# A change to a kernel

A Trainium2 kernel in raw Bass. Each change is traced through the code before it is run; then its result is given, and at the end why.

## The inputs

From the reference program:

~~~python
D_MODEL = 1024
BATCH = 1
SEQ = 256
DEPTH = 2
CHUNK = 64
Q_BLOCK = 128
CONV_WIDTH = 1024
CONV_GROUPS = 16
CONV_K = 3
MLA_HEADS = 16
QK_NOPE = 64
QK_ROPE = 32
V_DIM = 64
Q_LORA = 256
KV_LORA = 128
ROPE_THETA = 10000.0
N_BRANCH = 2
D_FF_DENSE = 2816
N_EXPERTS = 8
TOP_K = 2
D_FF_EXPERT = 1792
N_DENSE = (DEPTH + 1) // 2
N_MOE = DEPTH // 2
EPS = 1e-6
IN_SIZES = (CONV_WIDTH, CONV_WIDTH, CONV_WIDTH, Q_LORA, KV_LORA + QK_ROPE, N_BRANCH * D_MODEL)
IN_COLS = sum(IN_SIZES)
kernel_name = "hybrid_shortconv_mla_moe_trunk"
_drawn_inputs = setup_inputs
def setup_inputs(seed: int = 0) -> dict:
    key = jax.random.key(seed)
    ks = jax.random.split(key, 32)
    def nrm(k, shape, fan_in):
        return jax.random.normal(k, shape, jnp.float32) * (fan_in ** -0.5)
    def gain(k, shape):
        return 1.0 + 0.05 * jax.random.normal(k, shape, jnp.float32)
    x = jax.random.normal(ks[0], (BATCH, SEQ, D_MODEL), jnp.float32)
    offset = jax.random.randint(ks[1], (BATCH,), 0, 64, dtype=jnp.int32) * CHUNK
    positions = offset[:, None] + jnp.arange(SEQ, dtype=jnp.int32)[None, :]
    H = MLA_HEADS
    return {
        "x": x,
        "positions": positions,
        "norm_mix": gain(ks[2], (DEPTH, D_MODEL)),
        "w_in": nrm(ks[3], (DEPTH, D_MODEL, IN_COLS), D_MODEL),
        "b_gate": 0.02 * jax.random.normal(ks[4], (DEPTH, N_BRANCH * D_MODEL), jnp.float32),
        "conv_w": nrm(ks[5], (DEPTH, CONV_K, 1, CONV_WIDTH), CONV_K),
        "w_conv_out": nrm(ks[6], (DEPTH, CONV_WIDTH, D_MODEL), CONV_WIDTH),
        "norm_q": gain(ks[7], (DEPTH, Q_LORA)),
        "norm_kv": gain(ks[8], (DEPTH, KV_LORA)),
        "w_uq": nrm(ks[9], (DEPTH, Q_LORA, H * (QK_NOPE + QK_ROPE)), Q_LORA),
        "w_ukv": nrm(ks[10], (DEPTH, KV_LORA, H * (QK_NOPE + V_DIM)), KV_LORA),
        "w_attn_out": nrm(ks[11], (DEPTH, H * V_DIM, D_MODEL), H * V_DIM),
        "w_mix_out": nrm(ks[12], (DEPTH, D_MODEL, D_MODEL), D_MODEL),
        "norm_ffn": gain(ks[13], (DEPTH, D_MODEL)),
        "dense_w_gate": nrm(ks[14], (N_DENSE, D_MODEL, D_FF_DENSE), D_MODEL),
        "dense_w_up": nrm(ks[15], (N_DENSE, D_MODEL, D_FF_DENSE), D_MODEL),
        "dense_w_down": nrm(ks[16], (N_DENSE, D_FF_DENSE, D_MODEL), D_FF_DENSE),
        "router_w": nrm(ks[17], (N_MOE, D_MODEL, N_EXPERTS), D_MODEL),
        "moe_w_gate": nrm(ks[18], (N_MOE, N_EXPERTS, D_MODEL, D_FF_EXPERT), D_MODEL),
        "moe_w_up": nrm(ks[19], (N_MOE, N_EXPERTS, D_MODEL, D_FF_EXPERT), D_MODEL),
        "moe_w_down": nrm(ks[20], (N_MOE, N_EXPERTS, D_FF_EXPERT, D_MODEL), D_FF_EXPERT),
        "norm_final": gain(ks[21], (D_MODEL,)),
    }
def setup_inputs(seed=0):
    import zlib
    import numpy as np
    out = dict(_drawn_inputs(seed))
    spreads = {}
    factors = {'norm_q': 2.828, 'norm_kv': 3.466}
    for name, (base, spread) in spreads.items():
        noise = np.random.default_rng([zlib.crc32(name.encode()), seed]).standard_normal(out[name].shape)
        drawn = base * np.exp(spread * noise) if base else spread * noise
        out[name] = __import__('jax').numpy.asarray(drawn.astype(out[name].dtype))
    for name, factor in factors.items():
        out[name] = (out[name] * factor).astype(out[name].dtype)
    return out
~~~

## The kernel

This version passes the check below. Parts that the changes do not touch are left out, as marked.

~~~python
from contextlib import ExitStack
import concourse.bass as bass
import numpy as np
from concourse import mybir
F32 = mybir.dt.float32
F32R = mybir.dt.float32r
I32 = mybir.dt.int32
U32 = mybir.dt.uint32
ACT = mybir.ActivationFunctionType
ALU = mybir.AluOpType
AX = mybir.AxisListType.X
ds = bass.ds
P = 128
D = 1024
KC = D // P
S = 256
NT = S // P
DEPTH = 2
CHUNK = 64
CONV_K = 3
HEADS, NOPE, ROPE, VD = 16, 64, 32, 64
QK = NOPE + ROPE
RH = ROPE // 2
Q_LORA, KV_LORA = 256, 128
LAT = Q_LORA + KV_LORA + ROPE
LC = (Q_LORA + KV_LORA) // P
# ... lines 27 to 31 left out
NB = 512
HB = 256
HC = HB // P
SLOT = 2048
ROW = 2048
G_CHUNKS = ((0, 3), (3, 3), (6, 2))
COL_B, COL_C, COL_U, COL_LAT, COL_G = 0, D, 2 * D, 3 * D, 3 * D + LAT
BLK_LAT, BLK_CU, BLK_B, BLK_GATE0, BLK_UQ, BLK_UKV, BLK_CONV, BLK_GATE, BLK_CONV1, BLK_ATT, BLK_MIX, MIXER = (
    0, 1, 5, 7, 8, 9, 10, 11, 14, 15, 17, 19)
DENSE = F_DENSE // HB
MIX = (0, MIXER + DENSE)
FFN = (MIXER, 2 * MIXER + DENSE)
SLAB_SIZES = tuple(n * NB for _, n in G_CHUNKS)
LAT_SIZES = tuple(n * LAT for _, n in G_CHUNKS)
UQ_SIZES = (2 * NB,) * 3
UKV_SIZES = (2 * NB, NB, NB)
# ... lines 48 to 50 left out
def weight_slot(block, j):
    if isinstance(block, int) and (block >= MIX[1] or (block, j) == (MIX[1] - 1, 2)):
        return (j + 1) % 3
    return j
# ... lines 55 to 71 stand in the diff
GATE_CHUNKS = [0, 2, 3, 4, 6, 7, 8]
GATE_CHUNKS_LAST = [0, 2, 3, 4, 5, 6, 8]
HALF = F_EXPERT // 2
# ... lines 75 to 80 left out
GRANULES = [(r, k, n) for r in range(ROUNDS) for k in range(STEPS + 1) for n in range(GU_N + HK)
# ... lines 82 to 128 left out
def build_trunk(nc, x, positions, norm_mix, w_in, b_gate, conv_w, w_conv_out, norm_q, norm_kv, w_uq, w_ukv,
# ... lines 130 to 132 left out
    with ctx:
        sizeof = 4
        at = [(nc.sbuf_base + 31) // 32 * 32]
        def place(name, shape, dt=F32):
            t = nc.alloc_sbuf_tensor_at(name, shape, dt, offset=at[0])
            at[0] += (int(np.prod(shape[1:])) * sizeof + 31) // 32 * 32
            return t
        def regions(*groups):
            start, end, got = at[0], at[0], []
            for group in groups:
                at[0] = start
                got += [place(*t) for t in group]
                end = max(end, at[0])
            at[0] = end
            return got
        def sem(name):
            return ctx.enter_context(nc.semaphore(name))
        ident = place("ident", [P, P])
        cos = place("cos", [P, NT, RH])
        sin = place("sin", [P, NT, RH])
        COL_LAT_GAIN, COL_NORM = DEPTH * CONV_K * KC, DEPTH * (CONV_K * KC + LC)
# ... lines 154 to 169 left out
        raw, _, h_hi, h_lo = regions(
            [("raw", [P, 2, 3, SLOT])],
            [("raw_pad", [P, H_SLOTS[0], SLOT_W]), ("h_hi", [P, NT, D], F32R), ("h_lo", [P, NT, D], F32R)])
        w_hi = place("w_hi", [P, 3, SLOT], F32R)
        w_lo = place("w_lo", [P, 3, SLOT], F32R)
# ... lines 175 to 178 left out
        mixed, y_hi, y_lo = regions(
            [("mixed", [P, NT, D])],
            [("y_hi", [P, D], F32R), ("y_lo", [P, D], F32R)])
        gates, xn_hi, xn_lo, weighted_sum, hg = regions(
# ... lines 183 to 198 stand in the diff
             ("fold", [P, HALF], F32R),
             ("sel", [P, NT, 2 * P], F32R),
             ("selT", [P, 2, 2, S], F32R),
# ... lines 202 to 205 left out
             ("gate_sorted", [P, NT, EXPERTS]), ("slot_gate", [P, 2, 2])],
            [("early_pad", [P, 3, NT, D]), ("ang", [P, 4, NT, RH]), ("turns", [P, 4, NT, RH]), ("rowc", [NCOL, P]), ("row0", [KC, P]),
             ("pos_i", [P, NT], I32), ("posf", [P, NT]), ("freq", [P, RH])])
# ... lines 209 to 217 stand in the diff
        raw_slot = raw[:, :, :, :].rearrange("p a j (u n) -> p (a j u) n", n=SLOT_W)
        acc = proj[:, 1, :, :].rearrange("p t (c s) -> p (t c) s", s=S)
        hT = mixed[:, :, :].rearrange("p t (c s) -> p (t c) s", s=S)
        s_buf = mixed[:, 1, NB:NB + 3 * P]
# ... lines 222 to 228 stand in the diff
        y_of = ((y_hi, y_lo), (y1_hi, y1_lo))
        hT_small = [b[:, :].rearrange("p (c x s) -> p c x s", x=2, s=SMALL) for b in (hT_hi_buf, hT_lo_buf)]
# ... lines 231 to 237 stand in the diff
        raw_in = [sem(f"raw_in{j}") for j in range(3)]
        hi_made = [sem(f"hi_made{j}") for j in range(3)]
        lo_made = [sem(f"lo_made{j}") for j in range(3)]
        used = [sem(f"used{j}") for j in range(3)]
        h_in = [sem(f"h_in{u}") for u in range(2)]
        rows_in, gain_in, bias_in, router_in, pos_in = (sem(n) for n in (
            "rows_in", "gain_in", "bias_in", "router_in", "pos_in"))
        ident_made, consts_made, cols_tr, cols_made = (sem(n) for n in ("ident_made", "consts_made", "cols_tr", "cols_made"))
        row0_in, gain0_tr, gain0_made, first_hi, first_lo = (sem(n) for n in (
            "row0_in", "gain0_tr", "gain0_made", "first_hi", "first_lo"))
        first_in = [sem(f"first_in{c}") for c in range(KC)]
        first_tr, first_aT_hi, first_aT_lo = (sem(n) for n in ("first_tr", "first_aT_hi", "first_aT_lo"))
        sq_act, sq_dve, rstd_made = (sem(n) for n in ("sq_act", "sq_dve", "rstd_made"))
        tr_made, tr_hi, tr_lo = (sem(n) for n in ("tr_made", "tr_hi", "tr_lo"))
        out_made, act_out, dve_out = sem("out_made"), [sem("act_out0"), sem("act_out1")], [sem("dve_out0"), sem("dve_out1")]
        lat_squared, lat_rstd_made, lat_scaled, lat_tr, lat_hi, lat_lo = (sem(n) for n in (
            "lat_squared", "lat_rstd_made", "lat_scaled", "lat_tr", "lat_hi", "lat_lo"))
# ... lines 255 to 264 stand in the diff
        xn_hi_made, xn_lo_made, chosen_made, ranks_made, iota_made, flag_made, sel_made, x_hi_tr, x_lo_tr, x_hi_in, x_lo_in, selT_tr, selT_in, y_hi_made, y_lo_made, back_made = (
            sem(n) for n in ("xn_hi_made", "xn_lo_made", "chosen_made", "ranks_made", "iota_made", "flag_made", "sel_made", "x_hi_tr", "x_lo_tr",
                             "x_hi_in", "x_lo_in", "selT_tr", "selT_in", "y_hi_made", "y_lo_made", "back_made"))
        e_raw_in = [sem(f"e_raw_in{s}") for s in range(RAW_SLOTS)]
        e_hi_made, e_lo_made, e_used, e_silu_made, e_hid_made, e_hid_tr, e_hT_hi_made, e_hT_lo_made = (sem(n) for n in (
            "e_hi_made", "e_lo_made", "e_used", "e_silu_made", "e_hid_made", "e_hid_tr", "e_hT_hi_made", "e_hT_lo_made"))
        logits_made, lmax_made, lexp_made, rw_scaled, hT_act, hT_dve, ones_made, angle_made, sines_made = (sem(n) for n in (
            "logits_made", "lmax_made", "lexp_made", "rw_scaled", "hT_act", "hT_dve", "ones_made", "angle_made", "sines_made"))
        weighed, squared, var_made, weighted, scaled_act, scaled_dve, h_hi_made, h_lo_made, first_columns, order_made, gates_made, gate_tr, gate_in, e_fold_made, e_folded = (sem(n) for n in (
# ... lines 274 to 298 left out
        def tap_col(L, n, c):
            at_col = (L * CONV_K + n) * KC + c
            return cols[:, at_col:at_col + 1]
        def latent_gain_col(L, c):
            at_col = COL_LAT_GAIN + (2 * L + c if c < 2 else 2 * DEPTH + L)
# ... lines 304 to 306 left out
        def norm_gain_col(N, c):
            if N == 0:
                return gain0[:, c:c + 1]
            at_col = COL_NORM + (N % 2 * DEPTH + N // 2) * KC + c
            return cols[:, at_col:at_col + 1]
        def wait_out(eng, L, pair, t):
            if t == 0:
                eng.wait_ge(out_made, OUTS * L + 1 + pair + 1 - (2 if pair >= PAIR_CONV else 0))
            else:
                b, j = ((BLK_CU + pair, 2) if pair < PAIR_UQ else (BLK_UQ, pair - PAIR_UQ) if pair < PAIR_UKV else
                        (BLK_CONV + pair - PAIR_CONV, 2))
                eng.wait_ge(used[j], MIX[L] + b + 1)
        def kinds_apart(t):
            return t.rearrange("p (h x d) -> p x h d", x=2, d=VD)
        def kinds_first(t):
            return t.rearrange("p (x h d) -> p x h d", x=2, d=VD)
        def keys_bank(n):
# ... lines 324 to 329 stand in the diff
            if pair >= 2:
                wait_read(eng, L, pair - 2, t)
# ... lines 332 to 379 left out
        block = ctx.enter_context(nc.Block())
        @block.sync
        def _(sp):
            loaded_reg = sp.alloc_register("loaded")
            def load(b, j, first, parts, settled=False):
                at_span_start = isinstance(b, int) and b == first
                before = {FFN[0]: MIX[0], MIX[1]: FFN[0], FFN[1]: MIX[1]}.get(first) if at_span_start else first
                loaded = raw_value(b - 1, j, before) if settled or b >= 1 else None
                if not isinstance(b, int):
                    sp.reg_mov(loaded_reg, loaded)
                    loaded = sp.snap(loaded_reg)
                if settled or b >= 2:
                    sp.wait_ge(lo_made[j], b - 1)
                if settled or b >= 1:
                    sp.wait_ge(raw_in[j], loaded)
                for dst, src in parts:
                    sp.dma_start(dst, src).then_inc(raw_in[j], 16)
            def slot(b, j, n, width):
                return raw[:, b % 2, j, 0:n * width].rearrange("p (c n) -> p c n", n=width)
# ... lines 399 to 401 left out
            def chunks(w):
                return w.rearrange("(c p) n -> p c n", p=P)
# ... lines 404 to 420 left out
            for L in range(DEPTH):
                B = MIX[L]
                w_in_c = chunks(w_in[L])
                if L == 0:
                    for c, j, at_c in FIRST[2:]:
                        if c == 4:
                            input_half(1)
                        sp.dma_start(raw[:, 0, j, at_c * LAT:(at_c + 1) * LAT], w_in_c[:, c, COL_LAT:COL_LAT + LAT]).then_inc(
# ... lines 429 to 431 left out
                for s, col in enumerate((COL_C, COL_C + NB, COL_U, COL_U + NB, COL_B, COL_B + NB)):
                    slab(B + BLK_CU + s, B, w_in_c, col)
# ... lines 434 to 440 stand in the diff
                slab(B + BLK_CONV, B, chunks(w_conv_out[L]), 0)
                for g in range(1, 4):
# ... lines 443 to 450 left out
                else:
                    def expert_loads(r):
# ... lines 453 to 455 left out
                        for i in range(PER_ROUND * r, PER_ROUND * (r + 1)):
                            _, k, n = GRANULES[i]
# ... lines 458 to 486 left out
        def _(pool):
            links = [0]
            def link(ins):
                links[0] += 1
                ins.then_inc(pool_link, 1)
                pool.wait_ge(pool_link, links[0])
# ... lines 493 to 515 left out
            for L in range(DEPTH):
# ... lines 517 to 526 left out
                if L == 0:
                    pool.wait_ge(out_made, 3)
                    for t in range(NT):
# ... lines 530 to 538 stand in the diff
                    pool.iota(iota_i[:, :], pattern=[[1, ROUNDS * P]], base=1, channel_multiplier=0).then_inc(iota_made, 1)
                    link(pool.memset(ones[:, :], 1.0))
                    pool.affine_select(out=tri[:, :], in_=ones[:, :], compare_op=ALU.is_ge, fill=0.0, base=0,
# ... lines 542 to 554 left out
        def _(act):
            def hi(b, j, n, first, settled=False, by_kind=False):
                act.wait_ge(raw_in[j], raw_value(b, j, first))
                if settled or b >= 1:
                    reader, value = free_after(b, j) if isinstance(b, int) else (j, b)
                    act.wait_ge(used[reader], value)
                dst, src = w_hi[:, weight_slot(b, j), 0:n], raw[:, b % 2, j, 0:n]
                if by_kind:
                    dst, src = kinds_first(dst), kinds_apart(src)
                act.activation(dst, src, ACT.Copy).then_inc(hi_made[j], 1)
            def his(L, b):
                first = MIX[L] if b < MIXER else FFN[L]
# ... lines 567 to 583 left out
            def first_hi_of(b, first, part):
                cols_of = (slice(0, NB), slice(NB, SLAB_SIZES[0]))[part]
                act.wait_ge(raw_in[0], raw_value(b, 0, first))
                reader, value = free_after(b, 0)
                act.wait_ge(used[reader], value)
                act.activation(w_hi[:, weight_slot(b, 0), cols_of], raw[:, b % 2, 0, cols_of], ACT.Copy).then_inc((chunk_hi, hi_made[0])[part], 1)
            def values_in(L, c):
                act.wait_ge(used[2 * c], MIX[L] + BLK_UKV + 1)
# ... lines 592 to 600 stand in the diff
                    act.activation(dst(t), bank[2 * (pair % 2) + t][:, :], ACT.Copy,
                                   scale=rstd[2 * L][:, t:t + 1] if pair < PAIR_UQ else 1.0).then_inc(act_out[t], 1)
            def mixer(L):
# ... lines 604 to 649 left out
                for p in range(6):
# ... lines 651 to 664 left out
                    if p == 4:
                        for n in range(4):
                            act.wait_ge(z_tr, 4 * L + n + 1)
                            act.activation(zT[:, 2 * n:2 * n + 2, :], bank[B_T + n][:, :].rearrange("p (c s) -> p c s", s=S),
                                           ACT.Copy).then_inc(z_in, 1)
                hi(B + BLK_GATE0, 2, SLAB_SIZES[2], B)
                hi(B + BLK_UQ, 0, UQ_SIZES[0], B)
                for n in range(4):
                    act.wait_ge(prod_made, 4 * L + n + 1)
# ... lines 674 to 683 stand in the diff
                for j in (1, 2):
                    hi(B + BLK_CONV, j, SLAB_SIZES[j], B)
                values_in(L, 1)
# ... lines 687 to 693 stand in the diff
                    act.wait_ge(p_tr, HEADS * L + n - 1)
                    if n >= 4:
                        act.wait_ge(o_made, head_pairs(L, n // 2 - 1))
                    act.activation(pT[n % 2], bank[B_PT][:, 0:3 * P], ACT.Copy).then_inc(p_in, 1)
                def attended_hi(banks):
                    act.wait_ge(used[2], B + BLK_GATE + 3)
                    for n in banks:
# ... lines 701 to 711 stand in the diff
                        act.wait_ge(max_made, 2 * (HEADS * L + n))
                        if n >= 2:
                            act.wait_ge(p_tr, HEADS * L + n - 1)
                        act.activation(p_buf[:, 0:P], s_buf[:, 0:P], ACT.Exp, bias=neg_max[:, 0:1], scale=-1.0,
                                       accum_out=row_sum[:, 0:1]).then_inc(p_made, 1)
                        act.activation(p_buf[:, P:3 * P], s_buf[:, P:3 * P], ACT.Exp, bias=neg_max[:, 1:2], scale=-1.0,
                                       accum_out=row_sum[:, 1:2]).then_inc(p_made, 1)
# ... lines 719 to 877 left out
            def experts(r):
# ... lines 879 to 914 left out
                for i in range(PER_ROUND * r, PER_ROUND * (r + 1), 2):
                    for x in (i, i + 1):
# ... lines 917 to 922 left out
                        _, k, n = GRANULES[x]
# ... lines 924 to 942 left out
        def _(dve):
            links = [0]
            def link(*ins):
                for i in ins:
                    links[0] += 1
                    i.then_inc(dve_link, 1)
                dve.wait_ge(dve_link, links[0])
            def lo(b, j, n, by_kind=False):
                s = weight_slot(b, j)
                dve.wait_ge(hi_made[j], b + 1)
                dst, src, high = w_lo[:, s, 0:n], raw[:, b % 2, j, 0:n], w_hi[:, s, 0:n].bitcast(F32)
                if by_kind:
                    dst, src, high = kinds_first(dst), kinds_apart(src), kinds_first(high)
                dve.tensor_tensor(dst, src, high, ALU.subtract).then_inc(lo_made[j], 1)
            def first_lo_of(b, turn, part):
                cols_of = (slice(0, NB), slice(NB, SLAB_SIZES[0]))[part]
                dve.wait_ge((chunk_hi, hi_made[0])[part], (turn, b + 1)[part])
                s = weight_slot(b, 0)
# ... lines 961 to 969 stand in the diff
            def square_tile(N):
                wait_residual(dve, N)
# ... lines 972 to 1006 left out
            def heads_of(t, d):
                return t.rearrange("p (h d) -> p h d", d=d)
# ... lines 1009 to 1037 left out
            def mixer(L):
# ... lines 1039 to 1091 left out
                for p in range(6):
# ... lines 1093 to 1097 left out
                    if p == 1:
                        for c in range(LC):
                            dve.wait_ge(lat_hi, LC * L + (2 if c < 2 else 3))
                            dve.scalar_tensor_tensor(out=lT_lo[:, c, :], in0=bank[B_LT + c // 2][:, c % 2 * S:(c % 2 + 1) * S],
                                                     scalar=latent_gain_col(L, c),
# ... lines 1103 to 1109 stand in the diff
                            dve.tensor_tensor(proj[:, 0, t, :], proj[:, 0, t, :], proj[:, 1, t, :], ALU.mult).then_inc(z_made, 1)
                    if p == 4:
                        dve.wait_ge(z_in, 4 * L + 4)
# ... lines 1113 to 1122 left out
                for n in range(4):
                    part = acc[:, 2 * n:2 * n + 2, :]
                    dve.wait_ge(b_tr, 4 * L + n + 1)
                    dve.tensor_tensor(part, part, bank[B_T + n][:, :].rearrange("p (c s) -> p c s", s=S), ALU.mult).then_inc(prod_made, 1)
# ... lines 1127 to 1129 left out
                    dve.tensor_tensor(bT_lo[:, 2 * n:2 * n + 2, :], part, bT_hi[:, 2 * n:2 * n + 2, :].bitcast(F32),
                                      ALU.subtract).then_inc(prod_lo, 1)
                lo(B + BLK_UQ, 1, UQ_SIZES[1])
# ... lines 1133 to 1140 stand in the diff
                first_lo_of(B + BLK_CONV, L + 2, 1)
                move_keys(L, 2)
                move_keys(L, 3)
                for j in (1, 2):
# ... lines 1145 to 1151 stand in the diff
                        dve.wait_ge(heads_ready, 4 * L + 2)
                    link(dve.tensor_tensor(r[0], q1, c_b, ALU.mult), dve.tensor_tensor(r[1], q2, s_b, ALU.mult),
                         dve.tensor_tensor(r[2], q1, s_b, ALU.mult), dve.tensor_tensor(r[3], q2, c_b, ALU.mult))
# ... lines 1155 to 1160 stand in the diff
                        link(dve.reciprocal(row_inv, row_sum))
                        dve.tensor_scalar(p_buf[:, 0:P], p_buf[:, 0:P], row_inv[:, 0:1], None, ALU.mult).then_inc(p_scaled, 1)
# ... lines 1163 to 1168 left out
                    if 1 <= n <= HEADS:
                        dve.wait_ge(s_made, HEADS * L + n)
# ... lines 1171 to 1177 stand in the diff
                        dve.wait_ge(o_made, head_pairs(L, n // 2 - 1))
                        dve.tensor_copy(oT[:, n // 2 - 2, :], bank[B_O][:, 0:S]).then_inc(o_in, 1)
# ... lines 1180 to 1279 left out
            first = COL_NORM + (DEPTH + 1) * KC
# ... lines 1281 to 1392 left out
            def experts(r):
# ... lines 1394 to 1428 left out
                for i in range(PER_ROUND * r, PER_ROUND * (r + 1)):
                    _, k, n = GRANULES[i]
# ... lines 1431 to 1449 left out
        def _(pe):
            def product(dst, x_hi, x_lo, b_hi, b_lo, start, stop):
                pe.matmul(dst, x_hi, b_hi, start=start, stop=False)
                pe.matmul(dst, x_hi, b_lo, start=False, stop=False)
                return pe.matmul(dst, x_lo, b_hi, start=False, stop=stop)
            def tile(m, c, t):
                return m[:, c, t * P:(t + 1) * P]
            def w(L, j, c, n, width, m):
                return m[:, weight_slot(MIX[L], j), c * width:c * width + n]
            def slab(L, b, pair, x_hi, x_lo, use=None, after_granule_0=None, first_chunk=0):
                for j, (c0, nc_) in enumerate(G_CHUNKS):
# ... lines 1461 to 1466 left out
                    order = [(c, t) for c in range(nc_) for t in range(NT)] if by_chunk else [
# ... lines 1468 to 1505 left out
            def ukv(m, L, j, what):
                n = UKV_SIZES[j] // 2
                return m[:, weight_slot(MIX[L], j), what * n:(what + 1) * n]
            def values(L, t, c, j, cols_of):
# ... lines 1510 to 1520 stand in the diff
                    pe.wait_ge(row0_in, 16)
                    pe.transpose(bank[7][:, 0:KC], row0[:, :], ident[0:KC, 0:KC]).then_inc(gain0_tr, 1)
                    transpose_input(0)
                    keep_busy(B_LAT + 1, 8)
                for j, (c0, nc_) in enumerate(G_CHUNKS):
                    if L:
                        pe.wait_ge(lo_made[j], MIX[L] + BLK_LAT + 1)
# ... lines 1528 to 1573 left out
                def transpose_b():
                    for t in range(NT):
                        wait_read(pe, L, PAIR_B + 1, t)
# ... lines 1577 to 1603 stand in the diff
                        last = values(L, t, 1, j, slice((j - 1) * HB, j * HB))
# ... lines 1605 to 1610 stand in the diff
                        b, s = BLK_GATE + g, n % GATE_SLOTS
                        for c in range(*(GATE_CHUNKS_LAST if g == 2 else GATE_CHUNKS)[s:s + 2]):
                            j = c // 3
                            if c % 3 == 0:
                                pe.wait_ge(lo_made[j], MIX[L] + b + 1)
                            for t in range(NT):
                                if c == 0:
                                    wait_pair_free(pe, L, PAIR_GATE + g, t)
                                last = product(bank[2 * ((PAIR_GATE + g) % 2) + t][:, :], tile(aT_hi, c, t), tile(aT_lo, c, t),
                                               w(L, j, c % 3, NB, NB, w_hi), w(L, j, c % 3, NB, NB, w_lo), c == 0, c == KC - 1)
                                if c == KC - 1 and t == 0:
# ... lines 1622 to 1647 stand in the diff
                        if n >= 3:
                            pe.wait_ge(p_in, HEADS * L + n - 2)
                        for m in range(3):
                            last = pe.transpose(bank[B_PT][:, m * P:(m + 1) * P], p_buf[:, m * P:(m + 1) * P], ident[:, :])
                        last.then_inc(p_tr, 1)
                    if n >= 4 and n % 2 == 0:
                        j = n // 2 - 2
                        pe.wait_ge(p_in, HEADS * L + n - 2)
                        pe.wait_ge(o_in, head_pairs(L, j))
                        for kt, keys_part, cols_of in ((0, slice(0, S), slice(0, S)), (1, slice(S, 3 * P), slice(P, S))):
                            for x in range(2):
                                last = pe.matmul(bank[B_O][x * VD:(x + 1) * VD, cols_of], v[:, kt, (2 * j + x) * VD:(2 * j + x + 1) * VD],
                                                 pT[x][:, keys_part], start=kt == 0, stop=kt == 1, skip_group_check=True)
# ... lines 1661 to 1667 stand in the diff
                        transpose_tokens(src, tr_made, (u,))
                    return transposes
# ... lines 1670 to 1674 left out
            def gate_up(F, fb, j, between_tiles=None):
                pe.wait_ge(lo_made[j], F + 1)
# ... lines 1677 to 1947 left out
~~~

## The check

Each version is built for the chip and then run in the instruction-level simulator with its race detector on. The run must end, and the outputs must be finite and agree with the reference within bounds. A version can fail by a data race, a semaphore race, a deadlock, NaN or inf, wrong values, a read of memory that it has not written, or a refusal by the build. The simulator fills memory that was never written with NaN and refuses most reads of bytes that still belong to an earlier tile.

## Change 1, to the kernel above

~~~diff
--- before.py
+++ after.py
@@ -55,17 +55,18 @@
 def free_after(block, j):
     return {(MIX[1] - 1, 2): (0, MIX[1]), (MIX[1], 0): (1, MIX[1]), (MIX[1], 1): (2, MIX[1] - 1)}.get((block, j), (j, block))
 def raw_value(block, j, first):
+    paired = (0 if first == MIX[0] else 2 if first == FFN[1] else 1) + (first in MIX and block >= first + BLK_UQ)
     if j == 2:
-        return 16 * (block + 1)
+        return 16 * (block + 1) + 16 * paired
     doubled = {MIX[0]: 0, FFN[0]: 0, MIX[1]: DENSE, FFN[1]: DENSE}[first]
-    return 16 * (first + doubled) + (32 if first in FFN else 16) * (block - first + 1)
+    return 16 * (first + doubled + paired) + (32 if first in FFN else 16) * (block - first + 1)
 GRANULE_AHEAD = {6 * g + s: (BLK_GATE + g + 1, j) for g in range(2) for s, j in ((2, 0), (4, 1), (6, 2))}
 GRANULE_AHEAD.update({14: (BLK_CONV1, 0), HEADS + 2: (BLK_CONV1, 1)})
 LOW_PART_AT = {6 * g + s: (BLK_GATE + g + 1, j) for g in range(2) for s, j in ((3, 0), (6, 1), (7, 2))}
 LOW_PART_AT.update({HEADS + 1: (BLK_CONV1, 0), HEADS + 2: (BLK_CONV1, 1)})
 BIAS_AT = {8: 1, 14: 2}
 PAIR_CU, PAIR_B, PAIR_GATE0, PAIR_UQ, PAIR_UKV, PAIR_CONV, PAIR_GATE, PAIR_CONV1, PAIR_ATT, PAIR_MIX, PAIRS = (
-    0, 4, 6, 7, 10, 12, 13, 16, 17, 19, 21)
+    0, 4, 6, 7, 8, 10, 11, 14, 15, 17, 19)
 GATE_BLK = (BLK_GATE0, BLK_GATE, BLK_GATE + 1, BLK_GATE + 2)
 GATE_PAIR = (PAIR_GATE0, PAIR_GATE, PAIR_GATE + 1, PAIR_GATE + 2)
 GATE_SLOTS = 6
@@ -183,16 +184,16 @@
             [("gates", [P, NT, 2 * D])],
             [("xn_hi", [P, NT, D], F32R), ("xn_lo", [P, NT, D], F32R)],
             [("weighted_sum", [P, NT, D]), ("hg", [P, NT, D])])
-        xs, lT_hi, lT_lo, y1_hi, y1_lo = regions(
+        xs, lT_hi, lT_lo, rope_k2, y1_hi, y1_lo = regions(
             [("xs", [P, NT, D])],
-            [("lT_hi", [P, LC, S], F32R), ("lT_lo", [P, LC, S], F32R)],
+            [("lT_hi", [P, LC, S], F32R), ("lT_lo", [P, LC, S], F32R), ("rope_k2", [P, 2, S])],
             [("y1_hi", [P, D], F32R), ("y1_lo", [P, D], F32R)])
         bT_hi, bT_lo, w_hi_more, w_lo_more = regions(
             [("bT_hi", [P, KC, S], F32R), ("bT_lo", [P, KC, S], F32R)],
             [("w_hi_more", [P, 2, SLOT_W], F32R), ("w_lo_more", [P, 2, SLOT_W], F32R)])
-        (proj, zT, q, kT, v, sg_buf, hid_buf, hT_hi_buf, hT_lo_buf, rt, fold, sel, selT, slot_no, token_slot, chosen, tri, ones, tri_r, ones_r, counts, flag, iota_i, shift, ident_r, key, key_base, top, order, rank_of, moved, slot_sorted, gate_sorted, slot_gate, _, ang, turns, rowc, row0, pos_i, posf, freq) = regions(
+        (proj, zT, qT, kT, v, sg_buf, hid_buf, hT_hi_buf, hT_lo_buf, rt, fold, sel, selT, slot_no, token_slot, chosen, tri, ones, tri_r, ones_r, counts, flag, iota_i, shift, ident_r, key, key_base, top, order, rank_of, moved, slot_sorted, gate_sorted, slot_gate, _, ang, turns, rowc, row0, pos_i, posf, freq) = regions(
             [("proj", [P, 3, NT, D]), ("zT", [P, KC, S])],
-            [("q", [P, NT, HEADS * QK]), ("kT", [P, 3 * HEADS // 4, S]), ("v", [P, NT, HEADS * VD])],
+            [("qT", [P, 3 * HEADS // 4, S]), ("kT", [P, 3 * HEADS // 4, S]), ("v", [P, NT, HEADS * VD])],
             [("sg_buf", [P, HALF]), ("hid_buf", [P, HALF]),
              ("hT_hi_buf", [P, HALF], F32R), ("hT_lo_buf", [P, HALF], F32R),
              ("rt", [P, NT, 11, EXPERTS]),
@@ -209,9 +210,8 @@
         mask, p_buf, pT_even, gain = regions(
             [("mask", [P, 3 * P]), ("p_buf", [P, 3 * P]), ("pT_even", [P, 3 * P])],
             [("gain", [P, D])])
-        rope_k, k_rope, qT = regions(
-            [("rope_k", [P, 4, NT, RH]), ("k_rope", [P, NT, ROPE])],
-            [("qT", [P, S])])
+        rope_k = place("rope_k", [P, 4, NT, RH])
+        k_rope = place("k_rope", [P, NT, ROPE])
         sg, hid = (b[:, 0:NT * HB].rearrange("p (t n) -> p t n", n=HB) for b in (sg_buf, hid_buf))
         hT_hi, hT_lo = (b[:, 0:HC * S].rearrange("p (c s) -> p c s", s=S) for b in (hT_hi_buf, hT_lo_buf))
         hT_last_hi, hT_last_lo = selT[:, 0, :, :], selT[:, 1, :, :]
@@ -222,7 +222,8 @@
         pT = (pT_even[:, :], mixed[:, 0, NB:NB + 3 * P])
         oT = xs[:, :, :].rearrange("p t (c s) -> p (t c) s", s=S)
         kT_last = raw[:, 0, 2, SLAB_SIZES[2]:].rearrange("p (h s) -> p h s", s=S)
-        k_ropeT = raw[:, 1, 2, SLAB_SIZES[2]:SLAB_SIZES[2] + S]
+        qT_last = raw[:, 1, 2, SLAB_SIZES[2]:].rearrange("p (h s) -> p h s", s=S)
+        q_rope = mixed[:, 1, :].rearrange("p (t h d) -> p t h d", t=NT, d=ROPE)
         hi_slot, lo_slot = (
             [(b[:, :, :].rearrange("p j (u n) -> p (j u) n", n=SLOT_W), n) for n in (2, 3, 4, 5, 0, 1)] + [(more, 0), (more, 1)]
             for b, more in ((w_hi, w_hi_more), (w_lo, w_lo_more)))
@@ -231,7 +232,8 @@
         rope_t = mixed[:, 0, :].rearrange("p (n h d) -> p n h d", n=4, h=HEADS)
         assert at[0] <= nc.sbuf_usable_end, at[0] - nc.sbuf_usable_end
         bank = [ctx.enter_context(nc.psum_tensor(f"bank{i}", [P, NB], F32)) for i in range(8)]
-        B_QK, B_S, B_PT, B_O = 4, 5, 6, 7
+        B_S, B_PT, B_O = (4, 5), 6, 7
+        B_QR = (4, 5)
         B_T = 4
         T_FIRST, T_MIXER1 = (0, 1, 2, 3, 6, 7, 0, 1), (6, 7, 6, 7)
         B_LAT, B_LT = 4, 6
@@ -255,10 +257,10 @@
         z_made, z_tr, z_in, b_tr, prod_made, prod_hi, prod_lo = (sem(n) for n in (
             "z_made", "z_tr", "z_in", "b_tr", "prod_made", "prod_hi", "prod_lo"))
         chunk_hi, chunk_lo = sem("chunk_hi"), sem("chunk_lo")
-        keys_made, k_rope_made, k_rope_tr, k_rope_in, k_rope_spread = (sem(n) for n in (
-            "keys_made", "k_rope_made", "k_rope_tr", "k_rope_in", "k_rope_spread"))
-        heads_ready, keys_moved, keys_in, q_tr, q_in, s_made, max_made, p_made, p_tr, p_in, o_made, o_in = (sem(n) for n in (
-            "heads_ready", "keys_moved", "keys_in", "q_tr", "q_in", "s_made", "max_made", "p_made", "p_tr", "p_in", "o_made", "o_in"))
+        qk_made, k_rope_made, k_rope_tr, k_rope_in, k_rope_spread = (sem(n) for n in (
+            "qk_made", "k_rope_made", "k_rope_tr", "k_rope_in", "k_rope_spread"))
+        heads_ready, qk_act, qk_dve, q_tr, s_made, max_made, p_made, p_tr, p_in, o_made, o_in = (sem(n) for n in (
+            "heads_ready", "qk_act", "qk_dve", "q_tr", "s_made", "max_made", "p_made", "p_tr", "p_in", "o_made", "o_in"))
         p_scaled, gate_made, m_made = (sem(n) for n in ("p_scaled", "gate_made", "m_made"))
         gu_made, silu_made, hid_made, hid_tr, hT_hi_made, hT_lo_made, h_new = (sem(n) for n in (
             "gu_made", "silu_made", "hid_made", "hid_tr", "hT_hi_made", "hT_lo_made", "h_new"))
@@ -324,6 +326,21 @@
             return bank[B_T + n]
         def keys_of(n):
             return kT_last if n == 3 else kT[:, 4 * n:4 * n + 4, :]
+        def queries_of(n):
+            return qT_last if n == 3 else qT[:, 4 * n:4 * n + 4, :]
+        def wait_queries(eng, L, n):
+            if n % 2 == 0:
+                eng.wait_ge(qk_made, 6 * L + n // 2 + 1)
+            else:
+                eng.wait_ge(used[1 + n // 2], MIX[L] + BLK_UQ + 1)
+        def keys_count(L, n):
+            return 6 * L + 2 + n + 1
+        def queries_in(L, n):
+            return 12 * L + n + 1
+        def keys_in(L, n):
+            return 12 * L + 4 + n + 1
+        def rotary_in(L, n):
+            return 12 * L + 8 + n + 1
         def values_of(t, c):
             return v[:, t, c * NB:(c + 1) * NB]
         def wait_pair_free(eng, L, pair, t):
@@ -434,7 +451,10 @@
                 slab(B + BLK_GATE0, B, w_in_c, COL_G)
                 for j in range(3):
                     b = B + BLK_UQ
-                    load(b, j, B, [(slot(b, j, 2, NB), chunks(w_uq[L])[:, :, j * NB:(j + 1) * NB])])
+                    heads_uq = chunks(w_uq[L]).rearrange("p c (h d) -> p c h d", d=QK)
+                    part = heads_uq[:, :, :, NOPE:QK] if j == 0 else heads_uq[:, :, (j - 1) * HEADS // 2:j * HEADS // 2, 0:NOPE]
+                    dst = slot(b, j, 2, NB).rearrange("p c (h d) -> p c h d", d=part.shape[3])
+                    load(b, j, B, [(dst[:, c], part[:, c]) for c in range(2)])
                 for j, (c0, n) in enumerate(((0, 2), (2, 1), (3, 1))):
                     b = B + BLK_UKV
                     load(b, j, B, [(raw[:, b % 2, j, 0:n * NB], w_ukv[L][:, c0 * NB:(c0 + n) * NB])])
@@ -530,9 +550,15 @@
                         pool.dma_start(gates[:, t, :], b_gate[0].partition_broadcast(P)).then_inc(bias_in, 16)
                 pool.wait_ge(prod_lo, 4 * (L + 1))
                 pool.wait_ge(k_rope_in, L + 1)
+                for n in range(4):
+                    last = pool.memset(rope_k2[n * ROPE:(n + 1) * ROPE, 1 - n % 2, :], 0.0)
+                link(last)
                 for dst in (kT, kT_last):
-                    pool.tensor_copy(dst[NOPE:QK, :, :], k_ropeT[NOPE:QK, :].unsqueeze(1).to_broadcast(
-                        [ROPE, dst.shape[1], S])).then_inc(k_rope_spread, 1)
+                    groups = dst[:, :, :].rearrange("p (b y x) s -> p x b y s", y=2, x=2)
+                    for x, rows in ((0, slice(NOPE, P)), (1, slice(0, NOPE))):
+                        for b in range(dst.shape[1] // 4):
+                            last = pool.tensor_copy(groups[rows, x, b], rope_k2[rows, :, :])
+                last.then_inc(k_rope_spread, 1)
                 pool.wait_ge(o_made, head_pairs(L + 1, 0))
                 if L == 1:
                     pool.dma_start(gain[:, :], norm_ffn[1].partition_broadcast(P)).then_inc(gain_in, 16)
@@ -592,9 +618,21 @@
                 for t in range(NT):
                     act.activation(values_of(t, c), bank[2 * ((PAIR_UKV + c) % 2) + t][:, :], ACT.Copy).then_inc(act_out[t], 1)
             def even_keys_in(L, n):
-                act.wait_ge(keys_moved, 4 * L + n + 1)
+                act.wait_ge(qk_made, keys_count(L, n))
                 act.activation(keys_of(n)[0:NOPE, 0:4:2, :], keys_bank(n)[0:NOPE, :].rearrange("p (h s) -> p h s", s=S),
-                               ACT.Copy).then_inc(keys_in, 1)
+                               ACT.Copy).then_inc(qk_act, 1)
+            def even_queries_in(L, n):
+                wait_queries(act, L, n)
+                act.activation(queries_of(n)[0:NOPE, 0:4:2, :], keys_bank(n)[0:NOPE, :].rearrange("p (h s) -> p h s", s=S),
+                               ACT.Copy).then_inc(qk_act, 1)
+            def rotary_queries_in(L):
+                for t in range(NT):
+                    wait_out(act, L, PAIR_UQ, t)
+                    for x in range(2):
+                        last = act.activation(q_rope[:, t, :, :].rearrange("p (b x y) d -> p x b y d", y=2, x=2)[:, 1 - x],
+                                              bank[2 * (PAIR_UQ % 2) + t][:, :].rearrange("p (b y x d) -> p x b y d", y=2, x=2, d=ROPE)[:, x],
+                                              ACT.Copy)
+                    last.then_inc(act_out[t], 1)
             def out_copy(L, pair, dst):
                 for t in range(NT):
                     wait_out(act, L, pair, t)
@@ -674,10 +712,16 @@
                     act.activation(bT_hi[:, 2 * n:2 * n + 2, :], acc[:, 2 * n:2 * n + 2, :], ACT.Copy).then_inc(prod_hi, 1)
                 for j in (1, 2):
                     hi(B + BLK_UQ, j, UQ_SIZES[j], B)
+                act.wait_ge(lat_lo, LC * (L + 1))
+                rotary_queries_in(L)
+                hi(B + BLK_UKV, 0, UKV_SIZES[0], B, by_kind=True)
                 act.wait_ge(prod_lo, 4 * (L + 1))
-                for j in range(3):
-                    hi(B + BLK_UKV, j, UKV_SIZES[j], B, by_kind=True)
-                    out_copy(L, PAIR_UQ + j, lambda t: q[:, t, j * NB:(j + 1) * NB])
+                even_queries_in(L, 0)
+                even_queries_in(L, 1)
+                hi(B + BLK_UKV, 1, UKV_SIZES[1], B, by_kind=True)
+                even_queries_in(L, 2)
+                even_queries_in(L, 3)
+                hi(B + BLK_UKV, 2, UKV_SIZES[2], B, by_kind=True)
                 first_hi_of(B + BLK_CONV, B, 0)
                 first_hi_of(B + BLK_CONV, B, 1)
                 values_in(L, 0)
@@ -687,7 +731,11 @@
                 for n in range(4):
                     even_keys_in(L, n)
                 his(L, BLK_GATE)
-                act.wait_ge(heads_ready, 4 * (L + 1))
+                for n in range(4):
+                    act.wait_ge(q_tr, 2 * L + n // 2 + 1)
+                    act.activation(queries_of(n)[0:NOPE, 1:4:2, :],
+                                   bank[B_QR[n // 2]][0:NOPE, n % 2 * S:(n % 2 + 1) * S].unsqueeze(1).to_broadcast([NOPE, 2, S]),
+                                   ACT.Copy).then_inc(qk_act, 1)
                 out_copy(L, PAIR_CONV, lambda t: mixed[:, t, 0:NB])
                 act.activation(small[:, 60:61], ident[:, 0:1], ACT.Exp)
                 def transposed_p_in(n):
@@ -701,11 +749,6 @@
                         act.wait_ge(o_in, head_pairs(L, 2 * n + 2))
                         act.activation(aT_hi[:, 2 * n:2 * n + 2, :], oT[:, 2 * n:2 * n + 2, :], ACT.Copy).then_inc(tr_hi, 1)
                 for n in range(HEADS + 3):
-                    if n < HEADS:
-                        act.wait_ge(q_tr, HEADS * L + n + 1)
-                        if n:
-                            act.wait_ge(s_made, HEADS * L + n)
-                        act.activation(qT[0:QK, :], bank[B_QK][0:QK, 0:S], ACT.Copy).then_inc(q_in, 1)
                     if n == HEADS:
                         transposed_p_in(n)
                     if 1 <= n <= HEADS:
@@ -961,9 +1004,13 @@
                 dve.tensor_tensor(w_lo[:, s, cols_of], raw[:, b % 2, 0, cols_of], w_hi[:, s, cols_of].bitcast(F32),
                                   ALU.subtract).then_inc((chunk_lo, lo_made[0])[part], 1)
             def move_keys(L, n):
-                dve.wait_ge(keys_made, 4 * L + n + 1)
-                dve.tensor_copy(keys_of(n)[0:NOPE, 1:4:2, :],
-                                keys_bank(n)[NOPE:2 * NOPE, :].rearrange("p (h s) -> p h s", s=S)).then_inc(keys_moved, 1)
+                dve.wait_ge(qk_made, keys_count(L, n))
+                dve.tensor_copy(keys_of(n)[NOPE:2 * NOPE, 1:4:2, :],
+                                keys_bank(n)[NOPE:2 * NOPE, :].rearrange("p (h s) -> p h s", s=S)).then_inc(qk_dve, 1)
+            def odd_queries_in(L, n):
+                wait_queries(dve, L, n)
+                dve.tensor_copy(queries_of(n)[NOPE:2 * NOPE, 1:4:2, :],
+                                keys_bank(n)[NOPE:2 * NOPE, :].rearrange("p (h s) -> p h s", s=S)).then_inc(qk_dve, 1)
             def los(L, b):
                 for j in range(3 if b < MIXER else 2):
                     lo(MIX[L] + b, j, mixer_sizes(b)[j])
@@ -1103,7 +1150,9 @@
                                                      in1=lT_hi[:, c, :].bitcast(F32), op0=ALU.mult,
                                                      op1=ALU.subtract).then_inc(lat_lo, 1)
                         dve.wait_ge(k_rope_tr, L + 1)
-                        dve.tensor_copy(k_ropeT[NOPE:QK, :], bank[B_LT + 1][0:ROPE, S:2 * S]).then_inc(k_rope_in, 1)
+                        for n in range(4):
+                            last = dve.tensor_copy(rope_k2[n * ROPE:(n + 1) * ROPE, n % 2, :], bank[B_LT + 1][0:ROPE, S:2 * S])
+                        last.then_inc(k_rope_in, 1)
                     if p == 3:
                         for t in range(NT):
                             wait_read(dve, L, PAIR_B - 1, t)
@@ -1133,8 +1182,13 @@
                 dve.wait_ge(bias_in, 32 * (L + 1))
                 add_bias(0)
                 lo(B + BLK_UQ, 2, UQ_SIZES[2])
-                for j in range(3):
-                    lo(B + BLK_UKV, j, UKV_SIZES[j], True)
+                lo(B + BLK_UKV, 0, UKV_SIZES[0], True)
+                odd_queries_in(L, 0)
+                odd_queries_in(L, 1)
+                lo(B + BLK_UKV, 1, UKV_SIZES[1], True)
+                odd_queries_in(L, 2)
+                odd_queries_in(L, 3)
+                lo(B + BLK_UKV, 2, UKV_SIZES[2], True)
                 move_keys(L, 0)
                 move_keys(L, 1)
                 first_lo_of(B + BLK_CONV, L + 2, 0)
@@ -1145,7 +1199,7 @@
                     lo(B + BLK_CONV, j, SLAB_SIZES[j])
                 for t in range(NT):
                     wait_read(dve, L, PAIR_UKV - 1, t)
-                    q1, q2 = heads_of(q[:, t, :], QK)[:, :, NOPE:NOPE + RH], heads_of(q[:, t, :], QK)[:, :, NOPE + RH:]
+                    q1, q2 = q_rope[:, t, :, 0:RH], q_rope[:, t, :, RH:]
                     c_b, s_b = (m[:, t, :].unsqueeze(1).to_broadcast([P, HEADS, RH]) for m in (cos, sin))
                     r = [rope_t[:, n, :, :] for n in range(4)]
                     if t:
@@ -1155,6 +1209,11 @@
                     dve.tensor_tensor(q1, r[0], r[1], ALU.subtract).then_inc(heads_ready, 1)
                     dve.tensor_tensor(q2, r[2], r[3], ALU.add).then_inc(heads_ready, 1)
                 los(L, BLK_GATE)
+                for n in range(4):
+                    dve.wait_ge(q_tr, 2 * L + n // 2 + 1)
+                    dve.tensor_copy(queries_of(n)[NOPE:2 * NOPE, 0:4:2, :],
+                                    bank[B_QR[n // 2]][NOPE:2 * NOPE, n % 2 * S:(n % 2 + 1) * S].unsqueeze(1).to_broadcast(
+                                        [NOPE, 2, S])).then_inc(qk_dve, 1)
                 for n in range(HEADS + 3):
                     if 2 <= n <= HEADS + 1:
                         dve.wait_ge(p_made, 2 * (HEADS * L + n - 1))
@@ -1171,7 +1230,7 @@
                         if n >= 2:
                             dve.wait_ge(p_made, 2 * (HEADS * L + n - 1))
                         for t, keys_part in enumerate((slice(0, P), slice(P, 3 * P))):
-                            dve.tensor_tensor_reduce(out=s_buf[:, keys_part], in0=bank[B_S][:, keys_part], in1=mask[:, keys_part],
+                            dve.tensor_tensor_reduce(out=s_buf[:, keys_part], in0=bank[B_S[n % 2]][:, keys_part], in1=mask[:, keys_part],
                                                      scale=-SCALE, scalar=-MASKED, op0=ALU.add, op1=ALU.min,
                                                      accum_out=neg_max[:, t:t + 1]).then_inc(max_made, 1)
                     if n >= 4 and n % 2 == 0:
@@ -1510,11 +1569,31 @@
                 dst = bank[2 * ((PAIR_UKV + c) % 2) + t][:, cols_of]
                 return product(dst, tile(lT_hi, 2, t), tile(lT_lo, 2, t), ukv(w_hi, L, j, 1), ukv(w_lo, L, j, 1), True, True)
             def keys(L, n, j, first):
+                pe.wait_ge(qk_act, queries_in(L, n))
+                pe.wait_ge(qk_dve, queries_in(L, n))
                 for x in range(2):
                     pair = slice((first + x) * P, (first + x + 1) * P)
                     last = product(keys_bank(n)[:, x * S:(x + 1) * S], ukv(w_hi, L, j, 0)[:, pair], ukv(w_lo, L, j, 0)[:, pair],
                                    lT_hi[:, 2, :], lT_lo[:, 2, :], True, True)
                 return last
+            def queries(L, n, j):
+                for x in range(2):
+                    for c in range(2):
+                        at_col = c * NB + (n % 2 * 2 + x) * P
+                        pair, s = slice(at_col, at_col + P), weight_slot(MIX[L], j)
+                        last = product(keys_bank(n)[:, x * S:(x + 1) * S], w_hi[:, s, pair], w_lo[:, s, pair],
+                                       lT_hi[:, c, :], lT_lo[:, c, :], c == 0, c == 1)
+                return last
+            def transpose_rotary(L):
+                pe.wait_ge(heads_ready, 4 * (L + 1))
+                pe.wait_ge(qk_act, keys_in(L, 3))
+                pe.wait_ge(qk_dve, keys_in(L, 3))
+                for n in range(4):
+                    for t in range(NT):
+                        last = pe.transpose(bank[B_QR[n // 2]][:, n % 2 * S + t * P:n % 2 * S + (t + 1) * P],
+                                            q_rope[:, t, 4 * n:4 * n + 4, :].rearrange("p h d -> p (h d)"), ident[:, :])
+                    if n % 2:
+                        last.then_inc(q_tr, 1)
             def mixer(L):
                 if L == 0:
                     keep_busy(B_LAT + 1, 18)
@@ -1577,27 +1656,30 @@
                     pe.wait_ge(z_in, 4 * (L + 1))
                     transpose_tokens(lambda t: proj[:, 2, t, :], b_tr)
                 slab(L, BLK_GATE0, PAIR_GATE0, aT_hi, aT_lo, after_granule_0=transpose_b)
-                for j in range(3):
+                pe.wait_ge(lo_made[0], MIX[L] + BLK_UQ + 1)
+                for t in range(NT):
+                    wait_pair_free(pe, L, PAIR_UQ, t)
+                    for c in range(2):
+                        last = product(bank[2 * (PAIR_UQ % 2) + t][:, :], tile(lT_hi, c, t), tile(lT_lo, c, t),
+                                       w(L, 0, c, NB, NB, w_hi), w(L, 0, c, NB, NB, w_lo), c == 0, c == 1)
+                    if t == 0:
+                        last.then_inc(out_made, 1)
+                last.then_inc(used[0], 1)
+                pe.wait_ge(prod_made, 4 * (L + 1))
+                for j in (1, 2):
                     pe.wait_ge(lo_made[j], MIX[L] + BLK_UQ + 1)
-                    for t in range(NT):
-                        wait_pair_free(pe, L, PAIR_UQ + j, t)
-                        for c in range(2):
-                            last = product(bank[2 * ((PAIR_UQ + j) % 2) + t][:, :], tile(lT_hi, c, t), tile(lT_lo, c, t),
-                                           w(L, j, c, NB, NB, w_hi), w(L, j, c, NB, NB, w_lo), c == 0, c == 1)
-                        if t == 0:
-                            last.then_inc(out_made, 1)
-                    last.then_inc(used[j], 1)
+                    queries(L, 2 * j - 2, j).then_inc(qk_made, 1)
+                    queries(L, 2 * j - 1, j).then_inc(used[j], 1)
                 pe.wait_ge(lo_made[0], MIX[L] + BLK_UKV + 1)
-                pe.wait_ge(prod_made, 4 * (L + 1))
                 for n in range(2):
-                    keys(L, n, 0, 2 * n).then_inc(keys_made, 1)
+                    keys(L, n, 0, 2 * n).then_inc(qk_made, 1)
                 for t in range(NT):
                     wait_pair_free(pe, L, PAIR_UKV, t)
                     last = values(L, t, 0, 0, slice(0, NB))
                 last.then_inc(used[0], 1)
                 for j in (1, 2):
                     pe.wait_ge(lo_made[j], MIX[L] + BLK_UKV + 1)
-                    keys(L, j + 1, j, 0).then_inc(keys_made, 1)
+                    keys(L, j + 1, j, 0).then_inc(qk_made, 1)
                     for t in range(NT):
                         if j == 1:
                             wait_pair_free(pe, L, PAIR_UKV + 1, t)
@@ -1605,6 +1687,7 @@
                     last.then_inc(used[j], 1)
                 pe.wait_ge(prod_lo, 4 * (L + 1))
                 slab(L, BLK_CONV, PAIR_CONV, bT_hi, bT_lo, first_chunk=L + 2)
+                transpose_rotary(L)
                 for n in range(HEADS + 3):
                     if n < 3 * GATE_SLOTS:
                         g = n // GATE_SLOTS
@@ -1622,26 +1705,19 @@
                                     last.then_inc(out_made, 1)
                             if c in (2, 5, 7):
                                 last.then_inc(used[j], 1)
-                    if n < HEADS:
-                        if n == 0:
-                            pe.wait_ge(heads_ready, 4 * (L + 1))
-                            pe.wait_ge(keys_in, 4 * (L + 1))
-                        else:
-                            pe.wait_ge(q_in, HEADS * L + n)
-                        for t in range(NT):
-                            last = pe.transpose(bank[B_QK][0:QK, t * P:(t + 1) * P], q[:, t, n * QK:(n + 1) * QK], ident[:, :])
-                        last.then_inc(q_tr, 1)
                     if 1 <= n <= HEADS:
                         if n == 1:
-                            pe.wait_ge(k_rope_spread, 2 * (L + 1))
+                            pe.wait_ge(k_rope_spread, L + 1)
                             for t in range(NT):
                                 wait_read(pe, L, PAIR_UKV + 1, t)
-                        pe.wait_ge(q_in, HEADS * L + n)
-                        if n >= 2:
-                            pe.wait_ge(max_made, 2 * (HEADS * L + n - 1))
+                        if n == 1:
+                            pe.wait_ge(qk_act, rotary_in(L, 3))
+                            pe.wait_ge(qk_dve, rotary_in(L, 3))
+                        if n >= 3:
+                            pe.wait_ge(max_made, 2 * (HEADS * L + n - 2))
                         for t in range(NT):
-                            last = pe.matmul(bank[B_S][:, t * P:(2 * t + 1) * P], qT[0:QK, t * P:(t + 1) * P],
-                                             keys_of((n - 1) // 4)[0:QK, (n - 1) % 4, 0:(t + 1) * P], start=True, stop=True)
+                            last = pe.matmul(bank[B_S[n % 2]][:, t * P:(2 * t + 1) * P], queries_of((n - 1) // 4)[:, (n - 1) % 4, t * P:(t + 1) * P],
+                                             keys_of((n - 1) // 4)[:, (n - 1) % 4, 0:(t + 1) * P], start=True, stop=True)
                         last.then_inc(s_made, 1)
                     if 2 <= n <= HEADS + 1:
                         pe.wait_ge(p_scaled, 2 * (HEADS * L + n - 1))
@@ -1661,7 +1737,6 @@
                         last.then_inc(o_made, 1)
                 def half(src, u, sem_ready, value):
                     def transposes():
-                        pe.wait_ge(q_in, HEADS * (L + 1))
                         pe.wait_ge(max_made, 2 * HEADS * (L + 1))
                         pe.wait_ge(o_in, head_pairs(L + 1, 0))
                         pe.wait_ge(sem_ready, value)
~~~

### Trace

1. Hunks in order.
 - `raw_value` gains `paired`; the PAIR_ constants from UKV on drop by 2.
 - SBUF: `rope_k2` joins the `xs` region; `q` becomes `qT` [P,12,256]; `rope_k` and `k_rope` get their own space; `qT_last` is raw[:,1,2,1024:]; `q_rope` is mixed[:,1,:].
 - PSUM: `B_S`=(4,5), `B_QR`=(4,5).
 - Semaphores: `qk_made`, `qk_act`, `qk_dve`; helpers for their counts.
 - SP: w_uq is loaded as rotary columns (slot 0) and nope columns (slots 1, 2), two DMAs each.
 - Pool: memsets of `rope_k2`, eight copies, one `k_rope_spread`.
 - ACT and DVE: query copies, rotary copies, keys without `keys_moved`.
 - PE: `queries`, `transpose_rotary`, K=128 scores; the per-head q transposes go.

2. DMA counts. UQ now adds 32 to each `raw_in[j]`. In layer 0, block 8, j=2: 16·9+16=160, which is eight earlier blocks (128) plus 32. Block 7 has `paired`=0, giving 128. For j=0 at block 30, `load` uses `before`=FFN[0]: `paired`=1, 16·(19+1)+32·11=672, which is nineteen mixer blocks, one extra DMA and eleven doubled blocks. Symbolic dense blocks have `first` in FFN, so `first in MIX and ...` stops before comparing a register. In layer 1, `paired` is 1 before UQ and 2 from UQ. The counts close.

3. Loaded shapes. Slot 0: 16 heads × 32 = 512 per chunk. Slot 1: heads 0–7, slot 2: heads 8–15, each 8 × 64 = 512. Each DMA is [128, h, d] on both sides, with partitions leading. `queries` reads at c·512+(n%2·2+x)·128, two heads per 128 columns, so n=0,1 use slot 1 and n=2,3 slot 2. Both weight halves use `weight_slot`, as `hi` and `lo` do. Each x group ends before the next starts in the bank, so clearing the bits loses nothing.

4. Counts of the new semaphores. Per layer `qk_made` gets 2 from queries and 4 from keys: 6. `wait_queries` wants 6L+1 for n=0, 6L+2 for n=2, and `used[1]` or `used[2]` at MIX+9 for n=1, 3, which PE raises after those products. Keys want 6L+3..6L+6. `qk_act` and `qk_dve` each get queries 4, keys 4, rotary 4 = 12, matching offsets 0, 4, 8. Each has a single incrementing engine, in that order. No foreign increment can meet a wait.

5. Pair numbers. UQ=7 uses banks 2,3; UKV=8,9 uses 0,1 and 2,3; CONV=10 uses 0,1; GATE=11 uses 2,3. The parities equal the old ones. In `wait_out`, pair 7 gives `used[0]` at BLK_UQ; pair 10+k gives BLK_CONV+k, since both lists now step alike. `rotary_queries_in` raises `act_out[t]` once per t, one per remaining UQ pair. The definition of `OUTS` and the body of `wait_read` are left out; no verdict is drawn from them.

6. Do queries overwrite unread PSUM? They write banks 4–7. PE first waits `prod_made` 4(L+1), and DVE raises it after reading each bank of transposed b. `keys(n)` waits `queries_in(n)` on both readers. `transpose_rotary` waits `keys_in(L,3)` on both, and scores n=1 waits `rotary_in(L,3)` on both. Score n=1 uses bank 5, n=2 bank 4, n=3 bank 5 after `max_made` 2(16L+1), that is, head 1 read in both halves. n=16 waits for head 14, the last user of bank 4. Closed.

7. Bank conflict between ACT and DVE? The removed `keys_moved` wait kept them apart. Now ACT may read partitions 0–63 of bank 4 while DVE reads 64–127. The Trainium skill's PSUM page says a collision is per bank × 32-partition quadrant, and that different quadrants of one bank ran clean. Quadrants 0,1 against 2,3 are disjoint. The rotary copies split the same way, and PE raises `q_tr` only after finishing that bank. Closed, on that page's rule.

8. SBUF under `qT`. It lies over proj[:,0] and half of acc. ACT writes after `prod_lo` 4(L+1); DVE writes after its own `prod_lo` instructions. Earlier PE reads closed through `z_in` and `b_tr`. ACT writes even heads, rows 0–63, and DVE odd heads, rows 64–127; later the rotary fills exactly the complement. All 128 rows exist before the first score.

9. `q_rope` shares mixed[:,1,:] with `s_buf` and the CONV copy. ACT writes it after `lat_lo` 3(L+1). What mixed held earlier in the mixer is in left-out lines. Afterwards, DVE rotates it, PE transposes it after `heads_ready` 4(L+1), and the CONV `out_copy` comes after ACT's wait on `q_tr` 2L+2. `s_buf` is written after `s_made`, behind those transposes on PE. Rotation temporaries sit in mixed[:,0]. The in-place writes follow `link`. No late overwrite is found.

10. Layout of rotary parts. Output head 4b+2y+x goes to slot position 4b+2(1−x)+y. After transposing, odd heads land at rows 32y, even heads at 64+32y. ACT copies rows 0–63 to both odd heads of the group, DVE rows 64–127 to both even heads, so each query carries both rotary parts. `rope_k2` has the key at [32n, n%2] and zero at 1−n%2. For even y=0, rows 64–95 hold the key and 96–127 zero; y=1 reverses; odd likewise in rows 0–63. The foreign part meets zero. Values close.

11. `rope_k2` bytes: 2·3·256+512=2048 floats, the size of `xs`; it is oT chunks 6 and 7. oT chunk 6 is written at n=16, after `o_made`, which PE raises behind scores that waited `k_rope_spread`. DVE fills four blocks, Pool zeroes the other four after `k_rope_in`. Does `link(last)` cover the first three memsets? The GPSIMD page warns that consecutive Pool instructions do not synchronise cores, but completion needs every core, and each core serves its queue in turn; also each copy reads the rows of its own partitions. The same reasoning covers the final `k_rope_spread`, now L+1 for one increment. DVE and ACT groups ending in `last.then_inc` are strict FIFO by the PSUM page. Closed.

12. `qT_last` lifetime. Mixer slots on j=2 use at most 1024 floats, so the upper half is free. Dense block 19 would fill it; its load waits `lo_made[2]`≥18, thus low parts through block 17, whose `hi` waits for block 16, an attention-output block issued after all scores on PE. In layer 1 the expert loads could reach this range; their waits are left out.

13. Deadlock. ACT: UQ hi, rotary copy, UKV hi 0, queries 0,1, UKV hi 1, queries 2,3, UKV hi 2. PE: UQ 0, queries 0–3, then keys. DVE: low UQ 2, low UKV 0, odd queries 0,1, low UKV 1, queries 2,3, low UKV 2, keys. PE needs `prod_made` and the UQ low parts for all queries, no UKV low part; `hi` of UKV 1 needs `used[1]`, already due. PE's key 0 needs query copies ahead of it. The `q_tr` waits follow `his(L, BLK_GATE)`, which need only CONV used, before `transpose_rotary`. No cycle appears.

14. Legality and space. No GpSimd operand is PSUM; rows start at multiples of 32; access patterns take partitions from the leading dimension. Placed space shrinks: 192 floats replace 256.

15. Weighing: no certain fault. The riskiest new access is the concurrent ACT/DVE read of one bank, closed by the disjoint rows `[0:NOPE]` and `[NOPE:2 * NOPE]`. The remaining doubts are the unseen expert loads over `qT_last` and the earlier write into mixed. The forecast is a pass.

Verdict before the run: it passes the check (chance of passing: 75 in 100).

### Result

The version passed the check. It also gave the right result on a Trainium2 chip.

## Why change 1 passed

A near version failed with a data race:

~~~text
PsumBankConflict: PSUM bank conflict (core 0): Activation READ(bank4) and the earlier PE WRITE(bank4) both use PSUM bank 4, partitions 0-31, and nothing orders them: the earlier instruction is PE instruction #622 and engine Activation is only synchronized with PE instructions through #620.
Prior Instruction I-13605 :  PE Matmult out=[dt.float32@bank4_set+384:[[512, 128], [1, 128]]] in=[dt.float32@ident_49_set:[[128, 128], [1, 128]], dt.float32@mixed_66_set+1664:[[2048, 128], [1, 128]]] start_tensor_calc=True stop_tensor_calc=True is_transpose=True tile_size=(128, 128) tile_position=(0, 0)  update:S[q_tr]++1
[cut]
~~~

From that version to this one:

~~~diff
--- before.py
+++ after.py
@@ -733,5 +733,5 @@
                 his(L, BLK_GATE)
                 for n in range(4):
-                    act.wait_ge(q_tr, 4 * L + n + 1)
+                    act.wait_ge(q_tr, 2 * L + n // 2 + 1)
                     act.activation(queries_of(n)[0:NOPE, 1:4:2, :],
                                    bank[B_QR[n // 2]][0:NOPE, n % 2 * S:(n % 2 + 1) * S].unsqueeze(1).to_broadcast([NOPE, 2, S]),
@@ -1211,5 +1211,5 @@
                 los(L, BLK_GATE)
                 for n in range(4):
-                    dve.wait_ge(q_tr, 4 * L + n + 1)
+                    dve.wait_ge(q_tr, 2 * L + n // 2 + 1)
                     dve.tensor_copy(queries_of(n)[NOPE:2 * NOPE, 0:4:2, :],
                                     bank[B_QR[n // 2]][NOPE:2 * NOPE, n % 2 * S:(n % 2 + 1) * S].unsqueeze(1).to_broadcast(
@@ -1593,5 +1593,6 @@
                         last = pe.transpose(bank[B_QR[n // 2]][:, n % 2 * S + t * P:n % 2 * S + (t + 1) * P],
                                             q_rope[:, t, 4 * n:4 * n + 4, :].rearrange("p h d -> p (h d)"), ident[:, :])
-                    last.then_inc(q_tr, 1)
+                    if n % 2:
+                        last.then_inc(q_tr, 1)
             def mixer(L):
                 if L == 0:
~~~

The tightest place is the hand-over of the rotary transposes. `B_QR[n // 2]` puts two groups in one bank: n=0 in columns 0 to 255 of bank 4, n=1 in columns 256 to 511. The Trainium skill's PSUM rule works by bank and 32-partition quadrant, so disjoint columns protect nothing.

This version increments `q_tr` only under `if n % 2:`, after all four transposes of a bank, and both readers wait for `2 * L + n // 2 + 1`.

The near version incremented after every n, and ACT waited for `4 * L + n + 1`. The message names PE #622, writing bank 4 at column 384 from `mixed` at 1664: 1024 + 512 + 128, which is n=1, t=1. ACT was synchronized only through #620, the last transpose of n=0. The ACT instruction is cut; likely it is the n=0 copy, reading rows 0 to 63. DVE's early read of rows 64 to 127 had the same gap, though the message does not report it.

ACT and DVE reading one bank together is safe by the same rule, because their rows lie in different quadrants. `rotary_in(L, 3)` then holds the first score until both have read.

The trace in hindsight. The forecast was right. Step 7 decided it: "PE raises `q_tr` only after finishing that bank" is the very line the near version lacked. No step's conclusion proves false here. One added reason in step 11, "each copy reads the rows of its own partitions", does not keep the cores apart: a Pool instruction counts its cores from its start partition, so the memset of rows 32 to 63 and the copy of rows 0 to 63 use different cores on those rows. The wait in `link(last)` is what orders them. Recounts agree: block 8, j=2 gives 160; block 30 waits for 672; `qk_made` 6 and `qk_act` 12 per layer; 768+768+512=2048 floats. Steps 5, 9 and 12 leave `OUTS`, `wait_read`, the earlier contents of `mixed` and the expert loads to left-out lines; the pass shows no fault there in the simulator, and the chip run gave the right result.

To carry over. When several transposes share a PSUM bank and another engine copies the parts out, check that each copy is ordered against every write to that bank in those quadrants, not only against the writes of its own columns, since the Trainium skill's rule ignores columns.
